# A change to a kernel

A Trainium2 kernel in Tile for eight cores. Each change is traced through the code before it is run; then its result is given, and at the end why.

## The inputs

From the reference program:

~~~python
D_MODEL = 1024
BATCH = 1
SEQ = 512
DEPTH = 1
D_RNN = D_MODEL
RNN_HEADS = 8
RNN_HEAD_DIM = D_RNN // RNN_HEADS
RNN_CONV_WIDTH = 4
RGLRU_C = 8.0
D_CONV = D_MODEL
CONF_KERNEL = 31
D_FF = ((8 * D_MODEL // 3 + 127) // 128) * 128
N_BRANCH = 2
N_SUBLAYER = 3
FFN_RES_WEIGHT = 0.5
DEEPNORM_ALPHA = (2.0 * DEPTH) ** 0.25
DEEPNORM_BETA = (8.0 * DEPTH) ** -0.25
LN_EPS = 1e-5
IN_SPLITS = (D_RNN, 2 * D_RNN, 2 * D_RNN + 2 * D_CONV, 2 * D_RNN + 2 * D_CONV + D_MODEL)
D_IN = 2 * D_RNN + 2 * D_CONV + N_BRANCH * D_MODEL
kernel_name = "hybrid_rglru_conformer_deepnorm_adaln"
_first_inputs = setup_float32
_narrow_inputs = setup_float32
~~~

The reference program's inputs, by name, type and shape, before any split over the cores:

~~~text
x: bfloat16 [1, 512, 1024]
c: bfloat16 [1, 1024]
ada_w: bfloat16 [1024, 9216]
ada_b: bfloat16 [9216]
ffn1_w_gate: bfloat16 [1024, 2816]
ffn1_w_up: bfloat16 [1024, 2816]
ffn1_w_down: bfloat16 [2816, 1024]
ln1_g: bfloat16 [1024]
ln1_b: bfloat16 [1024]
w_in: bfloat16 [1024, 6144]
rnn_conv_w: bfloat16 [4, 1024]
rnn_conv_b: bfloat16 [1024]
rglru_w_r: bfloat16 [8, 128, 128]
rglru_b_r: bfloat16 [1024]
rglru_w_i: bfloat16 [8, 128, 128]
rglru_b_i: bfloat16 [1024]
rglru_lambda: bfloat16 [1024]
rnn_w_proj: bfloat16 [1024, 1024]
conf_dw_w: bfloat16 [31, 1024]
conf_dw_b: bfloat16 [1024]
conf_ln_g: bfloat16 [1024]
conf_ln_b: bfloat16 [1024]
conf_w_proj: bfloat16 [1024, 1024]
mix_w_out: bfloat16 [1024, 1024]
ln2_g: bfloat16 [1024]
ln2_b: bfloat16 [1024]
ffn2_w_gate: bfloat16 [1024, 2816]
ffn2_w_up: bfloat16 [1024, 2816]
ffn2_w_down: bfloat16 [2816, 1024]
ln3_g: bfloat16 [1024]
ln3_b: bfloat16 [1024]
~~~

## The kernel

This version passes the check below. Parts that the changes do not touch are left out, as marked.

~~~python
import concourse.bass as bass
from concourse import mybir
from concourse.masks import make_identity
BF = mybir.dt.bfloat16
F32 = mybir.dt.float32
I32 = mybir.dt.int32
ACT = mybir.ActivationFunctionType
OP = mybir.AluOpType
ALPHA = 2.0 ** 0.25
EPS = 1e-5
S8 = ("core_a", "core_b", "hbm")
G8 = [list(range(8))]
FT = [(0, 128), (128, 128), (256, 96)]
MAGIC = 1596981248.0
RS2, RS1, RS0 = 0.44611375, -1.38829149 / 0.44611375, 1.94222284 / 0.44611375
NH = 2
HS = 256
OWN = 32
LEAD = {"u1_half": (96.360, 95.814), "ffn1": (94.828, 382.124), "u2": (429.501, 36.255), "conf_branch": (31.891, 12.412), "conf_norm": (39.357, 6.330), "rnn_branch": (40.851, 7.308), "branch_gates": (7.332, -283.811), "mix": (54.940, 217.356), "u3": (-192.894, 442.922), "ffn2": (354.951, 299.254), "f": (-211.675, -72.145), "finish": (283.075, 89.233)}
def input_shard_spec():
    col, row, vec = (None, S8), (S8, None), (S8,)
    return {
        "c": (None, S8),
        "ada_w": row,
        "ffn1_w_gate": col, "ffn1_w_up": col, "ffn1_w_down": row,
        "ffn2_w_gate": col, "ffn2_w_up": col, "ffn2_w_down": row,
        "rnn_w_proj": col, "conf_w_proj": col, "mix_w_out": row,
        "rnn_conv_w": col, "conf_dw_w": col,
        "rnn_conv_b": vec, "rglru_b_r": vec, "rglru_b_i": vec, "rglru_lambda": vec, "conf_dw_b": vec,
        "rglru_w_r": (S8, None, None), "rglru_w_i": (S8, None, None),
    }
class Op:
    __slots__ = ("eng", "dur", "fn", "deps", "lat", "banks", "n", "prio", "start", "succ", "inst", "left", "ready", "lead", "done")
    def __init__(self, eng, dur, fn, deps, lat, banks, n):
        self.eng, self.dur, self.fn, self.deps, self.lat, self.banks, self.n = eng, dur, fn, deps, lat, banks, n
        self.start, self.succ, self.inst, self.lead = None, [], None, 0.0
class Plan:
    LAT = {"PE": 0.2, "V": 0.13, "A": 0.15, "GP": 0.15, "SP": 0.65, "DMA": 0.36}
    def __init__(self, banks):
        self.ops, self.last_w, self.readers, self.free, self.lead = [], {}, {}, banks, 0.0
    def op(self, eng, dur, fn, r=(), w=(), ps=(), lat=None, deps=()):
        d = set(deps)
        for k in r:
            if k in self.last_w:
                d.add(self.last_w[k])
        for k in w:
            if k in self.last_w:
                d.add(self.last_w[k])
            d.update(self.readers.get(k, ()))
        o = Op(eng, dur, fn, d, self.LAT[eng] if lat is None else lat, ps, len(self.ops))
        for p in ps:
            p.users.append(o)
        for k in r:
            self.readers.setdefault(k, []).append(o)
        for k in w:
            self.last_w[k] = o
            self.readers[k] = []
        o.lead = self.lead
        self.ops.append(o)
        return o
# ... lines 61 to 107 left out
    def __init__(self, make):
        self.make, self.tile, self.users, self.left = make, None, [], None
    def __getitem__(self, i):
        if self.tile is None:
            self.tile = self.make()
        return self.tile[i]
def kernel(tc, ins, outs):
    nc = tc.nc
    V, A, PE, GP, SP = nc.vector, nc.scalar, nc.tensor, nc.gpsimd, nc.sync
# ... lines 117 to 119 left out
    op = plan.op
    def bc_in(ap, n):
        return ap.unsqueeze(2).to_broadcast([ap.shape[0], ap.shape[1], n])
    def bc_mid(ap, n):
        return ap.unsqueeze(1).to_broadcast([ap.shape[0], n, ap.shape[1]])
    def after(i, to):
        tc.add_manual_dep(i.ins, to.ins.name,
                          mybir.DependencyInfo(mybir.DependencyClass.Sync, mybir.DependencyReason.DATA), reason="load throttle")
# ... lines 128 to 133 left out
    ):
        def ps(dt=F32):
            return Lazy(lambda: pp.tile([128, 512 if dt is F32 else 1024], dt, name="ps", tag="ps"))
        def tmp(n, shape=(128, 8, OWN), dt=F32, pool=None):
            return Lazy(lambda: (pool or wp).tile(list(shape), dt, name=n, tag=n))
        FULL = [128, 8, 8, OWN]
        RV = {}
        for n, shp, dt in [("m0", [128, 8, 16], F32), ("m1", [128, 8, 8], F32), ("mr", [128, 8, 48], F32)]:
            RV[n] = cp.tile(shp, dt, name="rv_" + n)
        for h in range(NH):
            for n in ("y", "u2", "za", "hs", "o", "u3", "z", "f"):
                RV[f"{n}{h}"] = cp.tile([128, 8, HS] if n == "za" else FULL, BF, name=f"rv_{n}{h}")
            RV[f"hb{h}"] = cp.tile([128, 8, OWN], BF, name=f"rv_hb{h}")
        with tc.collective(replica_groups=G8, shared_outs=[t[:] for t in RV.values()], sems=len(RV)) as cc:
            sem = dict(zip(RV, cc.sems))
            def bcast(n, src, r, us=1.456, **kw):
                def fn():
                    inc = cc.remote_dma_broadcast_einops(RV[n][:], src(), remote_sem=sem[n], **kw)
                    g.inst = cc.last_trigger
                    cc.wait_inc(sem[n], inc, acquire=[RV[n][:]])
                g = op("GP", 0.05, fn, r=r, w=[("sent", n)], lat=0.37)
                g.done = op("DMA", us, None, r=[("sent", n)], w=[("rv", n)])
                return g
            def a2a(n, src, r, f="a b", **kw):
                return bcast(n, src, r, rearrange=f"R p S {f} -> S p R {f}", **kw)
            def gather(n, src, r, f="d i", **kw):
                return bcast(n, src, r, repeat=f"R p {f} -> S p R {f}", **kw)
            recent = []
            def load(o, i, us, w, eng="SP", window=0, gate=(), deps=()):
                plan.lead = 0.0
                held = [recent[-window]] if 0 < window <= len(recent) else []
                def fn():
                    a.inst = {"SP": SP, "A": A, "GP": GP}[eng].dma_start(out=o(), in_=i)
                    for x in [*held, *gate]:
                        after(a.inst, x.inst)
                a = op(eng, 0.44, fn, deps=[*(x.done for x in gate), *deps, *(plan.last_w[("dma", id(x))] for x in held)], w=[("queue", eng)], lat=1.2 if eng == "GP" else 0.65)
                op("DMA", us, None, w=[("dma", id(a)), *w], deps=[a], lat=0.9)
                if window:
                    recent.append(a)
                return a
            c_sb = cp.tile([128, 1], BF, name="c_sb")
            adab = cp.tile([72, 128], BF, name="adab")
            sc_c = cp.tile([128, 1], BF, name="sc_c")
            lam = cp.tile([128, 1], BF, name="lam")
# ... lines 178 to 181 left out
            ada = Lazy(lambda: cp.tile([128, 9216], BF, name="ada", tag="big0"))
            load(lambda: ada[:, 0:1024], ins["ada_w"][:, 0:1024], 0.8, [("ada", 0)])
            load(lambda: ada[:, 1024:2048], ins["ada_w"][:, 1024:2048], 0.8, [("ada", 5)])
            xr = Lazy(lambda: cp.tile([128, 4, 1024], BF, name="xr", tag="big1"))
            xv = ins["x"][0].rearrange("(t p) d -> p t d", p=128)
            load(lambda: xr[:, 0:2, :], xv[:, 0:2, :], 1.59, [("xr", 0)])
            ident = cp.tile([128, 128], BF, name="ident")
            op("GP", 1.2, lambda: make_identity(nc, ident[:]), w=["ident"])
            vec = cp.tile([64, 128], BF, name="vec")
            own = cp.tile([40, 128], BF, name="own")
            op("V", 0.06, lambda: V.memset(own[:], 0.0), w=["own"])
            sp = cp.tile([128, 5], F32, name="sp")
            c4 = cp.tile([128, 2], F32, name="c4")
            def softplus_a():
                A.activation(sp[:, 0:1], lam[:], ACT.Abs)
                A.activation(sp[:, 1:2], sp[:, 0:1], ACT.Exp, scale=-1.0)
                A.activation(sp[:, 2:3], sp[:, 1:2], ACT.Ln, bias=1.0)
            def softplus_v():
                V.tensor_scalar(sp[:, 3:4], lam[:], -1.0, 0.0, OP.mult, OP.max)
                V.tensor_tensor(c4[:, 0:1], sp[:, 2:3], sp[:, 3:4], OP.add)
                V.tensor_scalar(c4[:, 1:2], c4[:, 0:1], 4.0, None, OP.mult)
                V.tensor_scalar(c4[:, 0:1], c4[:, 0:1], -4.0, None, OP.mult)
            op("A", 3.0, softplus_a, r=["lam"], w=["sp", "acts"])
            ones = cp.tile([128, 128], BF, name="ones")
            xbuf = cp.tile([128, 3 + 512], BF, name="xbuf")
            gbuf = cp.tile([128, 30 + 512], BF, name="gbuf")
            warm = cp.tile([128, 512], BF, name="warm")
            def memsets():
                V.memset(warm[:], 0.0)
                V.memset(ones[:], 1.0 / 1024.0)
                V.memset(xbuf[:, 0:3], 0.0)
                V.memset(gbuf[:, 0:30], 0.0)
            op("V", 0.5, memsets, w=["ones", "warm", ("xbuf", -1), ("gbuf", -1)])
            op("V", 0.8, softplus_v, r=["sp", "lam"], w=["c4"])
            mod = cp.tile([128, 72], F32, name="mod")
            adabT = cp.tile([128, 72], F32, name="adabT")
            ownT = cp.tile([128, 40], F32, name="ownT")
            vT = cp.tile([128, 64], F32, name="vT")
            def ada_send(n, lo, hi, r):
                pm = ps()
                mp = cp.tile([128, hi - lo], F32, name=f"mp{n}")
                n_ = (hi - lo) // len(r)
                for q, a in enumerate(range(lo, hi, n_)):
                    def mm(a=a):
                        for g in range(a, a + n_):
                            PE.matmul(pm[:, g - lo:g - lo + 1], lhsT=ada[:, g * 128:(g + 1) * 128], rhs=sc_c[:], start=True, stop=True)
                    op("PE", 0.027 * n_, mm, r=["sc_c", ("ada", r[q])], w=[pm], ps=[pm])
                op("V", 0.1, lambda: V.tensor_copy(mp[:], pm[:, 0:hi - lo]), r=[pm], w=[("mp", n)], ps=[pm])
                return gather(n, lambda: mp[:], [("mp", n)], "f", us=0.01 * (hi - lo))
            def ada_recv(n, lo, hi):
                def fn():
                    V.tensor_reduce(mod[:, lo:hi], RV[n][:].rearrange("p r f -> p f r"), mybir.AxisListType.X, OP.add)
                    V.tensor_tensor(mod[:, lo:hi], mod[:, lo:hi], adabT[:, lo:hi], OP.add)
                op("V", 0.6, fn, r=[("rv", n), "adabT"], w=[("mod", n)])
            def modc(k):
                return mod[:, 8 * k:8 * k + 8]
            w1 = {}
            def ffn_tiles(i):
                return (Lazy(lambda: cp.tile([128, 8, 352], BF, name=f"wg{i}", tag="wg")),
                        Lazy(lambda: cp.tile([128, 8, 352], BF, name=f"wu{i}", tag="wu")),
                        Lazy(lambda: cp.tile([128, 3, 1024], BF, name=f"wd{i}", tag="wd")))
            def load_gu(i, w, s, ks, **kw):
                v = ins["ffn%d_w_%s" % (i, ("gate", "up")[s])].rearrange("(k p) m -> p k m", p=128)
                sl = slice(ks[0], ks[-1] + 1)
                load(lambda: w[s][:, sl, :], v[:, sl, :], 0.27 * len(ks), [("w", s, k) for k in ks], **kw)
            def load_down(i, w, **kw):
                v = ins[f"ffn{i}_w_down"]
                load(lambda: w[2][:, 0:2, :], v[0:256, :].rearrange("(k p) m -> p k m", p=128), 1.56, [("w", 2, 0)], **kw)
                load(lambda: w[2][:96, 2, :], v[256:352, :], 0.6, [("w", 2, 1)], **kw)
# ... lines 251 to 257 left out
            load_gu(1, w1, 1, range(4, 8), **ev)
            load(lambda: ada[:, 2048:3072], ins["ada_w"][:, 2048:3072], 0.8, [("ada", 4)], **ev)
            load_down(1, w1, **ev)
            load(lambda: xr[:, 2:4, :], xv[:, 2:4, :], 1.59, [("xr", 1)], **ev)
            for q in range(3):
                cols = slice(3072 + 2048 * q, 5120 + 2048 * q)
                load(lambda cols=cols: ada[:, cols], ins["ada_w"][:, cols], 1.59, [("ada", 1 + q)], **ev)
            xo = cp.tile([64, 1024], BF, name="xo")
            for h in range(NH):
                load(lambda h=h: xo[32 * h:32 * h + 32, :], ins["x"][0, bass.ds(pid * OWN + h * HS, OWN), :], 0.2, [("xo", h)], gate=[m0])
            for i, n in enumerate(["ln1_g", "ln1_b", "ln2_g", "ln2_b", "ln3_g", "ln3_b", "conf_ln_g", "conf_ln_b"]):
                load(lambda i=i: vec[8 * i:8 * i + 8, :], ins[n].rearrange("(k p) -> k p", p=128), 0.02, [("vec", i)], eng="GP", deps=[m0])
            load(lambda: own[0:4, :], ins["rnn_conv_w"][:, :], 0.02, [("own", 0)], eng="A", deps=[plan.last_w["own"], m0])
            load(lambda: own[4:35, :], ins["conf_dw_w"][:, :], 0.02, [("own", 1)], eng="A", deps=[plan.last_w["own"], m0])
            for i, n in [(0, "rnn_conv_b"), (1, "rglru_b_r"), (2, "rglru_b_i"), (4, "conf_dw_b")]:
                load(lambda i=i: own[35 + i:36 + i, :], ins[n].rearrange("(o p) -> o p", o=1), 0.02, [("own", 2 + i)], eng="A", deps=[plan.last_w["own"], m0])
            KO = tuple(range(8))
            U1 = Lazy(lambda: cp.tile([128, 8, 512], BF, name="U1", tag="U1"))
            sc1p = cp.tile([128, 8], F32, name="sc1p")
            gains = cp.tile([128, 24], F32, name="gains")
            idle = ip.tile([128, 512], F32, name="idle")
            def keep_warm(us):
                for _ in range(int(us / 0.131)):
                    PE.matmul(idle[:, 0:256], lhsT=warm[:, 0:128], rhs=warm[:, 0:256], start=True, stop=True)
            def vec_T(src, o, rows, cols, r, w):
                p = ps(BF)
                op("PE", 0.12, lambda: PE.transpose(p[:, 0:rows], src, ident[0:rows, 0:rows]), r=["ident", *r], w=[p], ps=[p])
                op("V", 0.14, lambda: V.tensor_copy(o, p[:, 0:rows]), r=[p], w=[w], ps=[p])
            def u1_half(h):
                plan.lead = LEAD["u1_half"][h]
                for q in range(2):
                    pt = ps(BF)
                    for dd in range(4):
                        def tr(dd=dd, pt=pt, q=q):
                            for t in range(2):
                                PE.transpose(pt[:, dd * 256 + t * 128:dd * 256 + t * 128 + 128],
                                             xr[:, 2 * h + t, (2 * dd + q) * 128:(2 * dd + q + 1) * 128], ident[:])
                        op("PE", 0.16, tr, r=["ident", ("xr", h)], w=[pt], ps=[pt])
                    for dd in range(4):
                        d = 2 * dd + q
                        def mv(d=d, dd=dd, pt=pt, q=q):
                            o, i = U1[:, d, h * HS:(h + 1) * HS], pt[:, dd * 256:(dd + 1) * 256]
                            if q == 0:
                                V.tensor_scalar(o, i, sc1p[:, d:d + 1], mod[:, d:d + 1], OP.mult, OP.add)
                            else:
                                A.activation(o, i, ACT.Identity, scale=sc1p[:, d:d + 1], bias=mod[:, d:d + 1])
                        op("VA"[q], (0.32, 0.45)[q], mv, r=[pt, "sc1p"], w=[("U", h, d)], ps=[pt])
            vec_T(adab[:], adabT[:], 72, 0, ["adab"], "adabT")
            ada_recv("m0", 0, 16)
            op("V", 0.07, lambda: V.tensor_scalar(sc1p[:], modc(1), 1.0, None, OP.add), r=[("mod", "m0")], w=["sc1p"])
            u1_half(0)
            vec_T(own[:], ownT[:], 40, 0, ["own", *(("own", i) for i in (0, 1, 2, 3, 4, 6))], "ownT")
            diag = cp.tile([128, 35, 128], BF, name="diag")
            for j in range(35):
                def dg(j=j):
                    if j < 4:
                        GP.tensor_scalar(diag[:, j, :], ident[:], ownT[:, j:j + 1], None, OP.mult)
                    else:
                        GP.tensor_scalar(diag[:, j, :], ident[:], ownT[:, j:j + 1], 0.5, OP.mult, OP.mult)
                op("GP", 0.35, dg, r=["ident", "ownT"], w=[("diag", j)])
            hb_ri = cp.tile([128, 2], F32, name="hb_ri")
            op("V", 0.07, lambda: V.tensor_scalar(hb_ri[:], ownT[:, 36:38], 0.5, None, OP.mult), r=["ownT"], w=["hb_ri"])
            def evict(i, o, p, gain, r, w, ps_):
                if i % 2 == 0:
                    op("V", 0.39, lambda: V.tensor_scalar(o(), p(), gain(), None, OP.mult), r=r, w=w, ps=ps_)
                else:
                    op("A", 0.36, lambda: A.activation(o(), p(), ACT.Identity, scale=gain()), r=r, w=w, ps=ps_)
            def chunks(n, size):
                return [range(i, min(i + size, n)) for i in range(0, n, size)]
            def contract(p, pairs, keys, size=4, cost=0.131, m=128, n=HS, also=()):
                last = len(pairs) - 1
                for c in chunks(len(pairs), size):
                    def mm(c=c):
                        for i in c:
                            a, b = pairs[i]()
                            PE.matmul(p[:m, 0:n], lhsT=a, rhs=b, start=i == 0, stop=i == last)
                    op("PE", cost * len(c), mm, r=[k for i in c for k in keys[i]], w=[p], ps=[p, *also] if c[0] == 0 else [p])
            def ffn_up(w, rhs, key, h):
                h_sb = tmp("h_sb", (128, 3, HS), BF)
                for j, (o, m) in enumerate(FT):
                    pg, pu = ps(), ps()
                    for s, p in ((0, pg), (1, pu)):
                        contract(p, [lambda k=k, s=s, o=o, m=m: (w[s][:, k, o:o + m], rhs(k)) for k in KO],
                                 [[("w", s, k), key(k)] for k in KO], m=m, size=2 if j == 0 and h == 0 else 4, also=[pu] if s == 0 else ())
                    sg = tmp("sg", (128, HS))
                    op("A", 0.28, lambda pg=pg, sg=sg, m=m: A.activation(sg[:m], pg[:m, 0:HS], ACT.Silu), r=[pg], w=[sg], ps=[pg])
                    op("V", 0.34, lambda pu=pu, sg=sg, m=m, j=j: V.tensor_tensor(h_sb[:m, j, :], sg[:m], pu[:m, 0:HS], OP.mult),
                       r=[sg, pu], w=[(h_sb, j)], ps=[pu])
                return h_sb
            def ffn_down(w, h_sb, gain, gkey, ysend, key, extra=()):
                for d2 in range(4):
                    pd = ps()
                    for j, (o, m) in enumerate(FT):
                        def mm(j=j, m=m, d2=d2, pd=pd):
                            for dd in range(2):
                                d = 2 * d2 + dd
                                PE.matmul(pd[:, dd * HS:(dd + 1) * HS], lhsT=w[2][:m, j, d * 128:(d + 1) * 128],
                                          rhs=h_sb[:m, j, :], start=j == 0 and dd == 0, stop=j == 2 and dd == 1)
                        op("PE", 0.262, mm, r=[("w", 2, j // 2), (h_sb, j)], w=[pd], ps=[pd])
                    for dd in range(2):
                        d = 2 * d2 + dd
                        evict(d2, lambda d=d: ysend[:, :, d, :],
                              lambda pd=pd, dd=dd: pd[:, dd * HS:(dd + 1) * HS].rearrange("p (s i) -> p s i", s=8),
                              lambda d=d: gain[:, d:d + 1], [pd, gkey], [(key, d), *extra], [pd])
                return [(key, d) for d in range(8)]
            def norm(t, tb, rt, rtb, banks):
                sq, st = tmp("sq", dt=BF), ps()
                n4, xc = tmp("n4", (128, 5, OWN)), tmp("xc")
                op("A", 0.28, lambda: A.activation(sq[:], t(), ACT.Square), r=rt, w=[sq], ps=banks)
                def stat(src, o):
                    for d in range(8):
                        PE.matmul(st[:, o:o + OWN], lhsT=ones[:], rhs=src()[:, d, :], start=d == 0, stop=d == 7)
                op("PE", 0.22, lambda: stat(tb, 0), r=["ones", *rtb], w=[st], ps=[st])
                op("PE", 0.22, lambda: stat(lambda: sq[:], OWN), r=["ones", sq], w=[st], ps=[st])
                v, y, a, b, mean = ((lambda i=i: n4[:, i, :]) for i in range(5))
                def first():
                    A.activation(a(), st[:, 0:OWN], ACT.Square)
                    A.copy(mean(), st[:, 0:OWN])
                op("A", 0.18, first, r=[st], w=[(n4, 2), (n4, 4)], ps=[st])
                op("V", 0.11, lambda: V.scalar_tensor_tensor(v(), st[:, OWN:2 * OWN], EPS, a(), OP.add, OP.subtract), r=[st, (n4, 2)], w=[(n4, 0)], ps=[st])
                op("V", 0.335, lambda: V.tensor_tensor(xc[:], t(), bc_mid(mean(), 8), OP.subtract), r=[(n4, 4), *rt], w=[xc], ps=banks)
                op("V", 0.09, lambda: V.tensor_scalar(v(), v(), 0.5 * EPS, None, OP.max), r=[(n4, 0)], w=[(n4, 0)])
                op("V", 0.09, lambda: V.tensor_scalar(y().bitcast(I32), v().bitcast(I32), -0.5, MAGIC, OP.mult, OP.add), r=[(n4, 0)], w=[(n4, 1)])
                op("V", 0.1, lambda: V.tensor_tensor(a(), y(), y(), OP.mult), r=[(n4, 1)], w=[(n4, 2)])
                op("V", 0.1, lambda: V.tensor_tensor(b(), a(), v(), OP.mult), r=[(n4, 0), (n4, 2)], w=[(n4, 3)])
                op("V", 0.1, lambda: V.scalar_tensor_tensor(a(), b(), RS1, b(), OP.add, OP.mult), r=[(n4, 3)], w=[(n4, 2)])
                op("V", 0.1, lambda: V.scalar_tensor_tensor(y(), a(), RS0, y(), OP.add, OP.mult), r=[(n4, 2)], w=[(n4, 1)])
                return xc, n4
            def affine(o, xc, n4, g, b, coef, w, tag, eng="V"):
                z = tmp("aff" + tag)
                E, us = {"V": (V, 0.335), "GP": (GP, 0.61)}[eng]
                op(eng, us, lambda: E.tensor_tensor(z[:], xc[:], bc_in(g(), OWN), OP.mult), r=[xc, coef], w=[z])
                op(eng, us, lambda: E.tensor_tensor(z[:], z[:], bc_mid(n4[:, 1, :], 8), OP.mult), r=[z, (n4, 1)], w=[z])
                op(eng, us, lambda: E.tensor_tensor(o(), z[:], bc_in(b(), OWN), OP.add), r=[z, coef], w=w)
            xa = [cp.tile([128, 8, OWN], F32, name=f"xa{h}") for h in range(NH)]
            xhl = [cp.tile([128, 2, 8, OWN], BF, name=f"xhl{h}") for h in range(NH)]
            def split(h):
                op("A", 0.28, lambda: A.copy(xhl[h][:, 0], xa[h][:]), r=[("xa", h)], w=[("xh", h)])
                op("GP", 0.61, lambda: GP.tensor_tensor(xhl[h][:, 1], xa[h][:], xhl[h][:, 0], OP.subtract), r=[("xa", h), ("xh", h)], w=[("xl", h)])
            def post(h, src, n, a_, b_, coef, ag_=None, ab_=None):
                plan.lead = LEAD[n][h]
                recv, pr = RV[src], ps()
                def old():
                    for i in range(2):
                        PE.matmul(pr[:, 0:256], lhsT=ident[:], rhs=xhl[h][:, i].rearrange("p d i -> p (d i)"), start=i == 0, stop=False)
                op("PE", 0.262, old, r=["ident", ("xh", h), ("xl", h)], w=[pr], ps=[pr])
                def acc():
                    for r in range(8):
                        PE.matmul(pr[:, 0:256], lhsT=ident[:], rhs=recv[:, r, :, :].rearrange("p d i -> p (d i)"), start=False, stop=r == 7)
# ... lines 407 to 409 left out
                op("V", 0.335, lambda: V.tensor_copy(tb[:], t()), r=[pr], w=[tb], ps=[pr])
                xc, n4 = norm(t, lambda: tb[:], [pr], [tb], [pr])
                u = cp.tile([128, 8, OWN], BF, name=f"{n}s{h}")
                affine(lambda: u[:], xc, n4, a_, b_, coef, [("us", n, h)], "a")
                if ag_ is not None:
                    g = gather(f"{n}{h}", lambda: u[:], [("us", n, h)])
                    affine(lambda: xa[h][:], xc, n4, ag_, ab_, coef, [("xa", h)], "b", "GP")
                    split(h)
                else:
                    g = bcast(f"{n}{h}", lambda: u[:], [("us", n, h)], repeat="R p d i -> S p d R i")
                return g
            co = cp.tile([128, 88], F32, name="co")
            A1, B1, AG, AB, A2, B2, AG2, AB2, CG, CB, G3 = ((lambda i=i: co[:, 8 * i:8 * i + 8]) for i in range(11))
            lnv = {n: (lambda i=i: vT[:, 8 * i:8 * i + 8]) for i, n in enumerate(["g1", "b1", "g2", "b2", "g3", "b3", "cg", "cb"])}
            def ffn1(h, ysend):
                plan.lead = LEAD["ffn1"][h]
                hh = ffn_up(w1, lambda k: U1[:, k, h * HS:(h + 1) * HS], lambda k: ("U", h, k), h)
                r = ffn_down(w1, hh, gains, "g1", ysend, ("ys", h))
                return a2a(f"y{h}", lambda: ysend[:], r)
            ysend = [cp.tile(FULL, BF, name=f"ys{h}") for h in range(NH)]
            ada_send("m1", 16, 24, [4])
            ada_recv("m1", 16, 24)
            op("V", 0.07, lambda: V.tensor_scalar(gains[:, 0:8], modc(2), 0.5, 0.5, OP.mult, OP.add), r=[("mod", "m1")], w=["g1"])
            ada_send("mr", 24, 72, [1, 2, 3])
            y0 = ffn1(0, ysend[0])
            px = ps(BF)
            def xo_T():
                for d in range(8):
                    PE.transpose(px[:, d * 64:(d + 1) * 64], xo[:, d * 128:(d + 1) * 128], ident[0:64, 0:64])
            op("PE", 0.4, xo_T, r=["ident", ("xo", 0), ("xo", 1)], w=[px], ps=[px])
            for h in range(NH):
                op("V", 0.33, lambda h=h: V.tensor_scalar(xa[h][:], px[:, 0:512].rearrange("p (d h i) -> p h d i", d=8, h=2)[:, h], ALPHA, None, OP.mult),
# ... lines 442 to 445 left out
            tmp8 = cp.tile([128, 16], F32, name="tmp8")
            def coefs(i):
                sh, sc, g, b, a_, b_, ag_, ab_ = [(3, 4, "g1", "b1", A1, B1, AG, AB), (6, 7, "g2", "b2", A2, B2, AG2, AB2)][i]
                s = tmp8[:, 8 * i:8 * i + 8]
                V.tensor_scalar(s, modc(sc), 1.0, None, OP.add)
                V.scalar_tensor_tensor(a_(), lnv[g](), RS2, s, OP.mult, OP.mult)
                V.tensor_tensor(b_(), lnv[b](), s, OP.mult)
                V.tensor_tensor(b_(), b_(), modc(sh), OP.add)
                V.tensor_scalar(ag_(), lnv[g](), ALPHA * RS2, None, OP.mult)
                V.tensor_scalar(ab_(), lnv[b](), ALPHA, None, OP.mult)
                if i == 1:
                    V.tensor_scalar(CG(), lnv["cg"](), 0.5 * RS2, None, OP.mult)
                    V.tensor_scalar(G3(), lnv["g3"](), RS2, None, OP.mult)
                    V.tensor_scalar(CB(), lnv["cb"](), 0.5, None, OP.mult)
                    V.tensor_scalar(gains[:, 8:16], modc(5), 0.5, 0.5, OP.mult, OP.add)
                    V.tensor_scalar(gains[:, 16:24], modc(8), 0.5, 0.5, OP.mult, OP.add)
            op("V", 0.6, lambda: coefs(0), r=["vT", ("mod", "mr")], w=["co1"])
            op("V", 1.0, lambda: coefs(1), r=["vT", ("mod", "mr")], w=["co2"])
            win = cp.tile([128, 6, 8, 128], BF, name="win")
            wri = cp.tile([128, 2, 128], BF, name="wri")
            def load_win(j, gate):
                load(lambda: win[:, j, :, :], ins["w_in"][:, bass.ds(pid * 128 + j * 1024, 128)].rearrange("(k p) m -> p k m", p=128),
                     1.456, [("win", j)], window=3, gate=gate)
            load_win(3, [y0])
            load_win(2, [y0])
            load_win(0, [y0])
            for i, n in enumerate(["rglru_w_r", "rglru_w_i"]):
                load(lambda i=i: wri[:, i, :], ins[n][0], 0.18, [("wri", i)], gate=[y0])
            load_win(1, [y0])
            u20 = post(0, "y0", "u2", A1, B1, "co1", AG, AB)
            u1_half(1)
            y1 = ffn1(1, ysend[1])
            load_win(4, [u20])
            load_win(5, [y1])
            def load_proj(n, gate):
                t = cp.tile([128, 8, 128], BF, name=n + "_sb")
                load(lambda: t[:], ins[n].rearrange("(k p) m -> p k m", p=128), 1.456, [n], window=3, gate=gate)
                return t
            wrn = load_proj("rnn_w_proj", [y1])
            wcf = load_proj("conf_w_proj", [y1])
            wmx = cp.tile([128, 1024], BF, name="wmx")
            load(lambda: wmx[:], ins["mix_w_out"][:, :], 0.76, ["wmx"], window=3, gate=[y1])
            hprev = [None]
            gates_sb = Lazy(lambda: cp.tile([128, 2, 2 * HS], F32, name="gates", tag="big0"))
            osend = Lazy(lambda: cp.tile([128, 2] + FULL[1:], BF, name="osend", tag="big1"))
            zsend = Lazy(lambda: cp.tile([128, 2] + FULL[1:], BF, name="zsend", tag="U1"))
            def proj(h, j, p):
                U = RV[f"u2{h}"]
                contract(p, [lambda k=k: (win[:, j, k, :], U[:, :, k, :]) for k in range(8)], [[("win", j), ("rv", f"u2{h}")]] * 8)
            def conf_branch(h):
                plan.lead = LEAD["conf_branch"][h]
                lo = h * HS
                p2, p2b = ps(), ps()
                proj(h, 3, p2)
                proj(h, 2, p2b)
                tb_ = tmp("tcb", (128, HS), pool=w1p)
                op("A", 0.28, lambda: A.activation(tb_[:], p2[:, 0:HS], ACT.Tanh, scale=0.5), r=[p2], w=[tb_], ps=[p2])
                op("V", 0.335, lambda: V.scalar_tensor_tensor(gbuf[:, 30 + lo:30 + lo + HS], tb_[:], 1.0, p2b[:, 0:HS], OP.add, OP.mult),
                   r=[tb_, p2b], w=[("gbuf", h)], ps=[p2b])
                p4 = ps()
                contract(p4, [lambda j=j: (diag[:, 4 + j, :], gbuf[:, lo + j:lo + j + HS]) for j in range(31)],
                         [[("diag", 4 + j), ("gbuf", h), ("gbuf", h - 1)] for j in range(31)], size=4)
                hb = cp.tile([128, 8, OWN], BF, name=f"hb{h}")
                op("A", 0.36, lambda: A.activation(hb[:], p4[:, 0:HS].rearrange("p (s i) -> p s i", s=8), ACT.Identity, bias=ownT[:, 39:40]),
                   r=[p4], w=[("hb", h)], ps=[p4])
                return a2a(f"hb{h}", lambda: hb[:], [("hb", h)], "f", us=0.18)
            def rnn_branch(h):
                plan.lead = LEAD["rnn_branch"][h]
                lo = h * HS
                p1, pc = ps(), ps()
                proj(h, 0, p1)
                op("A", 0.28, lambda: A.copy(xbuf[:, 3 + lo:3 + lo + HS], p1[:, 0:HS]), r=[p1], w=[("xbuf", h)], ps=[p1])
                contract(pc, [lambda j=j: (diag[:, j, :], xbuf[:, lo + j:lo + j + HS]) for j in range(4)],
                         [[("diag", j), ("xbuf", h), ("xbuf", h - 1)] for j in range(4)])
                xc, tr, ti, a, mt, a2, g2 = (tmp(n, (128, HS), pool=w1p) for n in ("xcv", "tr", "ti", "a", "mt", "a2", "g2"))
                xcb = tmp("xcb", (128, HS), BF, w1p)
                op("A", 0.36, lambda: A.activation(xcb[:], pc[:, 0:HS], ACT.Identity, bias=ownT[:, 35:36]), r=[pc], w=[xcb], ps=[pc])
                op("V", 0.39, lambda: V.tensor_scalar(xc[:], pc[:, 0:HS], ownT[:, 35:36], None, OP.add), r=[pc], w=[xc], ps=[pc])
                p3, p3b = ps(), ps()
                contract(p3, [lambda: (wri[:, 0, :], xcb[:])], [[xcb, ("wri", 0)]])
                contract(p3b, [lambda: (wri[:, 1, :], xcb[:])], [[xcb, ("wri", 1)]])
                op("A", 0.36, lambda: A.activation(tr[:], p3[:, 0:HS], ACT.Tanh, scale=0.5, bias=hb_ri[:, 0:1]), r=[p3, "hb_ri"], w=[tr], ps=[p3])
                op("A", 0.49, lambda: A.activation(mt[:], tr[:], ACT.Tanh, scale=c4[:, 1:2], bias=c4[:, 1:2]), r=[tr, "c4"], w=[mt])
                op("A", 0.49, lambda: A.activation(a[:], tr[:], ACT.Exp, scale=c4[:, 0:1], bias=c4[:, 0:1]), r=[tr, "c4"], w=[a])
                op("A", 0.36, lambda: A.activation(ti[:], p3b[:, 0:HS], ACT.Tanh, scale=0.5, bias=hb_ri[:, 1:2]), r=[p3b, "hb_ri"], w=[ti], ps=[p3b])
                op("V", 0.335, lambda: V.tensor_tensor(a2[:], a[:], a[:], OP.mult), r=[a], w=[a2])
                op("V", 0.335, lambda: V.scalar_tensor_tensor(a2[:], a2[:], 1.0, mt[:], OP.add, OP.mult), r=[a2, mt], w=[a2])
                op("V", 0.335, lambda: V.scalar_tensor_tensor(ti[:], ti[:], 1.0, xc[:], OP.add, OP.mult), r=[ti, xc], w=[ti, xc])
                op("V", 0.3, lambda: V.tensor_scalar(a2[:], a2[:], 1e-30, None, OP.max), r=[a2], w=[a2])
                op("V", 0.3, lambda: V.tensor_scalar(tr[:].bitcast(I32), a2[:].bitcast(I32), -0.5, MAGIC, OP.mult, OP.add), r=[a2], w=[tr])
                op("V", 0.335, lambda: V.tensor_tensor(xc[:], tr[:], tr[:], OP.mult), r=[tr], w=[xc])
                op("V", 0.335, lambda: V.tensor_tensor(mt[:], xc[:], a2[:], OP.mult), r=[xc, a2], w=[mt])
                op("V", 0.335, lambda: V.scalar_tensor_tensor(xc[:], mt[:], RS1, mt[:], OP.add, OP.mult), r=[mt], w=[xc])
                op("V", 0.335, lambda: V.scalar_tensor_tensor(tr[:], xc[:], RS0, tr[:], OP.add, OP.mult), r=[xc, tr], w=[tr])
                op("V", 0.335, lambda: V.tensor_tensor(a2[:], a2[:], tr[:], OP.mult), r=[tr, a2], w=[a2])
                op("V", 0.335, lambda: V.scalar_tensor_tensor(ti[:], a2[:], 0.5 * RS2, ti[:], OP.mult, OP.mult), r=[a2, ti], w=[ti])
                hr = cp.tile([128, HS], F32, name=f"hr{h}")
                prev = hprev[0]
                op("V", 0.58, lambda: V.tensor_tensor_scan(hr[:], a[:], ti[:], 0.0 if h == 0 else prev[:, HS - 1:HS], OP.mult, OP.add),
                   r=[a, ti, ("hr", h - 1)], w=[("hr", h)])
                hprev[0] = hr
                p5 = ps()
                proj(h, 1, p5)
                op("A", 0.28, lambda: A.activation(g2[:], p5[:, 0:HS], ACT.Square), r=[p5], w=[g2], ps=[p5])
                op("V", 0.335, lambda: V.scalar_tensor_tensor(g2[:], g2[:], 1.0 / 0.044715, p5[:, 0:HS], OP.add, OP.mult), r=[g2, p5], w=[g2], ps=[p5])
                op("A", 0.31, lambda: A.activation(g2[:], g2[:], ACT.Tanh, scale=0.7978845608028654 * 0.044715), r=[g2], w=[g2])
                op("V", 0.335, lambda: V.scalar_tensor_tensor(g2[:], g2[:], 1.0, p5[:, 0:HS], OP.add, OP.mult), r=[g2, p5], w=[g2], ps=[p5])
                za = cp.tile([128, HS], BF, name=f"za{h}")
                op("V", 0.335, lambda: V.scalar_tensor_tensor(za[:], g2[:], 0.5, hr[:], OP.mult, OP.mult), r=[g2, ("hr", h)], w=[("za", h)])
                return gather(f"za{h}", lambda: za[:], [("za", h)], "f")
            def branch_gates(h):
                plan.lead = LEAD["branch_gates"][h]
                p6 = [ps(), ps()]
                for q in range(2):
                    proj(h, 4 + q, p6[q])
                    op("A", 0.28, lambda q=q: A.activation(gates_sb[:, h, q * HS:(q + 1) * HS], p6[q][:, 0:HS], ACT.Tanh, scale=0.5),
                       r=[p6[q]], w=[("gates", h, q), *(("ada", i) for i in range(6))], ps=[p6[q]])
            def conf_norm(h):
                plan.lead = LEAD["conf_norm"][h]
                hb = RV[f"hb{h}"]
                key = ("rv", f"hb{h}")
                xc, n4 = norm(lambda: hb[:], lambda: hb, [key], [key], [])
                z, tz = tmp("z", pool=w1p), tmp("tz", pool=w1p)
                affine(lambda: z[:], xc, n4, CG, CB, "co2", [z], "a")
                op("A", 0.31, lambda: A.activation(tz[:], z[:], ACT.Tanh), r=[z], w=[tz])
                hs = cp.tile([128, 8, OWN], BF, name=f"hs{h}")
                op("V", 0.335, lambda: V.scalar_tensor_tensor(hs[:], tz[:], 1.0, z[:], OP.add, OP.mult), r=[tz, z], w=[("hs", h)])
                return gather(f"hs{h}", lambda: hs[:], [("hs", h)])
            def mix(h):
                plan.lead = LEAD["mix"][h]
                Z, H = RV[f"za{h}"], RV[f"hs{h}"]
                pa, pb = ps(), ps()
                contract(pa, [lambda k=k: (wrn[:, k, :], Z[:, k, :]) for k in range(8)], [["rnn_w_proj", ("rv", f"za{h}")]] * 8)
                contract(pb, [lambda k=k: (wcf[:, k, :], H[:, :, k, :]) for k in range(8)], [["conf_w_proj", ("rv", f"hs{h}")]] * 8)
                ma, mb = tmp("ma", (128, HS), pool=w1p), tmp("mb", (128, HS), pool=w1p)
                mg = tmp("mg", (128, HS), BF, w1p)
                for q, (m_, p) in enumerate([(ma, pa), (mb, pb)]):
                    op("V", 0.335, lambda q=q, m_=m_, p=p: V.scalar_tensor_tensor(m_[:], gates_sb[:, h, q * HS:(q + 1) * HS], 1.0, p[:, 0:HS], OP.add, OP.mult),
                       r=[p, ("gates", h, q)], w=[m_], ps=[p])
                op("V", 0.335, lambda: V.tensor_tensor(mg[:], ma[:], mb[:], OP.add), r=[ma, mb], w=[mg])
                for d2 in range(4):
                    po = ps()
                    def mm(d2=d2, po=po):
                        for dd in range(2):
                            d = 2 * d2 + dd
                            PE.matmul(po[:, dd * HS:(dd + 1) * HS], lhsT=wmx[:, d * 128:(d + 1) * 128], rhs=mg[:], start=dd == 0, stop=dd == 1)
                    op("PE", 0.262, mm, r=["wmx", mg], w=[po], ps=[po])
                    for dd in range(2):
                        d = 2 * d2 + dd
                        evict(d2, lambda d=d: osend[:, h][:, :, d, :],
                              lambda po=po, dd=dd: po[:, dd * HS:(dd + 1) * HS].rearrange("p (s i) -> p s i", s=8),
                              lambda d=d: gains[:, 8 + d:9 + d], [po, "co2"], [("os", h, d), ("xr", 0), ("xr", 1)] if h == 0 else [("os", h, d)], [po])
                return a2a(f"o{h}", lambda: osend[:, h], [("os", h, d) for d in range(8)])
            def ffn2(h):
                plan.lead = LEAD["ffn2"][h]
                U = RV[f"u3{h}"]
                hh = ffn_up(w2, lambda k: U[:, :, k, :], lambda k: ("rv", f"u3{h}"), 2)
                extra = [("U", a, b) for a in range(2) for b in range(8)] if h == 0 else []
                r = ffn_down(w2, hh, gains[:, 16:24], "co2", Lazy(lambda: zsend[:, h]), ("zs", h), extra)
                return a2a(f"z{h}", lambda: zsend[:, h], r)
            def finish(h):
                plan.lead = LEAD["finish"][h]
                O = RV[f"f{h}"]
                for t in range(2):
                    ob = tmp("ob", (128, 1024), BF)
                    for q in range(2):
                        pt = ps(BF)
                        def tr(q=q, pt=pt, t=t):
                            for d in range(4):
                                PE.transpose(pt[:, d * 128:(d + 1) * 128], O[:, 4 * q + d, 4 * t:4 * t + 4, :].rearrange("p r i -> p (r i)"), ident[:])
                        op("PE", 0.3, tr, r=["ident", ("rv", f"f{h}")], w=[pt], ps=[pt])
                        if q == 0:
                            op("V", 0.5, lambda ob=ob, pt=pt: V.tensor_copy(ob[:, 0:512], pt[:, 0:512]), r=[pt], w=[(ob, q)], ps=[pt])
                        else:
                            op("A", 0.5, lambda ob=ob, pt=pt: A.copy(ob[:, 512:1024], pt[:, 0:512]), r=[pt], w=[(ob, q)], ps=[pt])
                    r0 = h * HS + t * 128
                    op("SP", 0.4, lambda ob=ob, r0=r0: SP.dma_start(out=out[0, r0:r0 + 128, :], in_=ob[:]), r=[(ob, 0), (ob, 1)], w=[("out", h, t)])
# ... lines 623 to 656 left out
~~~

## The check

Each version is built for the chip and then run in the instruction-level simulator with its race detector on. The run must end, and the outputs must be finite and agree with the reference within bounds. A version can fail by a data race, a semaphore race, a deadlock, NaN or inf, wrong values, a read of memory that it has not written, or a refusal by the build. The simulator fills memory that was never written with NaN and refuses most reads of bytes that still belong to an earlier tile. Tile gives a tile its slot at its first write; tiles of one tag take their slots in the order in which the code first writes them, while other ready work may be reordered; a deadlock over slots is found when the kernel is built. The race detector takes semaphore waits and drains, with what follows from them, as order. Queue order serves between TensorE's matmuls and transposes, except in the row-tile case below; on another engine it does not order a compute instruction's write after an earlier compute instruction's read, whatever the distance. It also counts as data races, when nothing orders them, two engines on one PSUM bank and 32-partition quadrant, reads included; two matmuls from different row tiles of one tiling mode into one bank and quadrant; and two Pool instructions in which different Q7 cores both read or both write the same 16 partitions, the cores being counted from each operand's start partition. A wait on an engine's compute instruction covers its earlier compute instructions. Most reads of SBUF or PSUM bytes last written under another tensor's name are refused, padding included.

## Change 1, to the kernel above

~~~diff
--- before.py
+++ after.py
@@ -204,13 +204,13 @@
             op("A", 3.0, softplus_a, r=["lam"], w=["sp", "acts"])
             ones = cp.tile([128, 128], BF, name="ones")
             xbuf = cp.tile([128, 3 + 512], BF, name="xbuf")
-            gbuf = cp.tile([128, 30 + 512], BF, name="gbuf")
+            gbuf = cp.tile([128, 4, 8 + 128], BF, name="gbuf")
             warm = cp.tile([128, 512], BF, name="warm")
             def memsets():
                 V.memset(warm[:], 0.0)
                 V.memset(ones[:], 1.0 / 1024.0)
                 V.memset(xbuf[:, 0:3], 0.0)
-                V.memset(gbuf[:, 0:30], 0.0)
+                V.memset(gbuf[:, :, 0:8], 0.0)
             op("V", 0.5, memsets, w=["ones", "warm", ("xbuf", -1), ("gbuf", -1)])
             op("V", 0.8, softplus_v, r=["sp", "lam"], w=["c4"])
             mod = cp.tile([128, 72], F32, name="mod")
@@ -307,14 +307,40 @@
             op("V", 0.07, lambda: V.tensor_scalar(sc1p[:], modc(1), 1.0, None, OP.add), r=[("mod", "m0")], w=["sc1p"])
             u1_half(0)
             vec_T(own[:], ownT[:], 40, 0, ["own", *(("own", i) for i in (0, 1, 2, 3, 4, 6))], "ownT")
-            diag = cp.tile([128, 35, 128], BF, name="diag")
-            for j in range(35):
-                def dg(j=j):
-                    if j < 4:
-                        GP.tensor_scalar(diag[:, j, :], ident[:], ownT[:, j:j + 1], None, OP.mult)
-                    else:
-                        GP.tensor_scalar(diag[:, j, :], ident[:], ownT[:, j:j + 1], 0.5, OP.mult, OP.mult)
-                op("GP", 0.35, dg, r=["ident", "ownT"], w=[("diag", j)])
+            diag = cp.tile([128, 4, 128], BF, name="diag")
+            for j in range(4):
+                op("GP", 0.35, lambda j=j: GP.tensor_scalar(diag[:, j, :], ident[:], ownT[:, j:j + 1], None, OP.mult), r=["ident", "ownT"], w=[("diag", j)])
+            shiftI = cp.tile([128, 4, 224], BF, name="shiftI")
+            wpad = cp.tile([128, 40], BF, name="wpad")
+            dup = cp.tile([128, 32], BF, name="dup")
+            tap = cp.tile([128, 4, 40], F32, name="tap")
+            big0 = Lazy(lambda: cp.tile([128, 9216], BF, name="big0", tag="big0"))
+            def gates_sb(h, q):
+                return big0[:, 1024 * h + 512 * q:1024 * h + 512 * (q + 1)].bitcast(F32)
+            def cw(g):
+                return big0[:, 4608 + 1152 * g:4608 + 1152 * (g + 1)].rearrange("p (f c) -> p f c", c=32)
+            def shifted():
+                GP.memset(shiftI[:], 0.0)
+                GP.tensor_copy(shiftI[:, :, 96:128], ident[:].rearrange("p (g c) -> p g c", g=4))
+            op("GP", 1.2, shifted, r=["ident"], w=["shiftI"])
+            def move(o, g):
+                return shiftI[:, g, 96 - 32 * o:224 - 32 * o]
+            def taps_v():
+                V.memset(wpad[:], 0.0)
+                V.tensor_scalar(wpad[:, 5:36], ownT[:, 4:35], 0.5, None, OP.mult)
+                V.tensor_copy(wpad[:, 39:40], ownT[:, 39:40])
+                with nc.allow_low_precision("one term of each sum is not zero"):
+                    V.tensor_reduce(dup[:], ident[:].rearrange("p (s c) -> p c s", s=4), mybir.AxisListType.X, OP.add)
+            op("V", 0.4, taps_v, r=["ownT", "ident"], w=["wpad", "dup"])
+            ptap = ps()
+            def taps_mm():
+                for g in range(4):
+                    for s_ in range(4):
+                        for e in range(4):
+                            PE.matmul(ptap[:, 40 * g + e:40 * g + e + 33:4], lhsT=move(s_, g), rhs=wpad[:, 3 + s_ - e:3 + s_ - e + 33:4], start=s_ == 0 and e == 0, stop=False)
+                        PE.matmul(ptap[:, 40 * g + 36:40 * g + 37], lhsT=move(s_, g), rhs=wpad[:, 39:40], start=False, stop=s_ == 3)
+            op("PE", 2.2, taps_mm, r=["wpad", "shiftI"], w=[ptap], ps=[ptap])
+            op("V", 0.25, lambda: V.tensor_copy(tap[:, :, 0:37], ptap[:, 0:160].rearrange("p (g f) -> p g f", g=4)[:, :, 0:37]), r=[ptap], w=["tap"], ps=[ptap])
             hb_ri = cp.tile([128, 2], F32, name="hb_ri")
             op("V", 0.07, lambda: V.tensor_scalar(hb_ri[:], ownT[:, 36:38], 0.5, None, OP.mult), r=["ownT"], w=["hb_ri"])
             def evict(i, o, p, gain, r, w, ps_):
@@ -461,6 +487,8 @@
                     V.tensor_scalar(gains[:, 16:24], modc(8), 0.5, 0.5, OP.mult, OP.add)
             op("V", 0.6, lambda: coefs(0), r=["vT", ("mod", "mr")], w=["co1"])
             op("V", 1.0, lambda: coefs(1), r=["vT", ("mod", "mr")], w=["co2"])
+            for g in range(4):
+                op("GP", 2.5, lambda g=g: GP.tensor_tensor(cw(g), bc_mid(dup[:], 36), bc_in(tap[:, g, 0:36], 32), OP.mult), r=["dup", "tap"], w=[("cw", g), *(("ada", i) for i in range(6))])
             win = cp.tile([128, 6, 8, 128], BF, name="win")
             wri = cp.tile([128, 2, 128], BF, name="wri")
             def load_win(j, gate):
@@ -486,7 +514,6 @@
             wmx = cp.tile([128, 1024], BF, name="wmx")
             load(lambda: wmx[:], ins["mix_w_out"][:, :], 0.76, ["wmx"], window=3, gate=[y1])
             hprev = [None]
-            gates_sb = Lazy(lambda: cp.tile([128, 2, 2 * HS], F32, name="gates", tag="big0"))
             osend = Lazy(lambda: cp.tile([128, 2] + FULL[1:], BF, name="osend", tag="big1"))
             zsend = Lazy(lambda: cp.tile([128, 2] + FULL[1:], BF, name="zsend", tag="U1"))
             def proj(h, j, p):
@@ -500,14 +527,35 @@
                 proj(h, 2, p2b)
                 tb_ = tmp("tcb", (128, HS), pool=w1p)
                 op("A", 0.28, lambda: A.activation(tb_[:], p2[:, 0:HS], ACT.Tanh, scale=0.5), r=[p2], w=[tb_], ps=[p2])
-                op("V", 0.335, lambda: V.scalar_tensor_tensor(gbuf[:, 30 + lo:30 + lo + HS], tb_[:], 1.0, p2b[:, 0:HS], OP.add, OP.mult),
-                   r=[tb_, p2b], w=[("gbuf", h)], ps=[p2b])
-                p4 = ps()
-                contract(p4, [lambda j=j: (diag[:, 4 + j, :], gbuf[:, lo + j:lo + j + HS]) for j in range(31)],
-                         [[("diag", 4 + j), ("gbuf", h), ("gbuf", h - 1)] for j in range(31)], size=4)
+                gl = tmp("gl", (128, 4, HS // 4), BF, w1p)
+                op("V", 0.335, lambda: V.scalar_tensor_tensor(gl[:].rearrange("p s n -> p n s"), tb_[:].rearrange("p (n s) -> p n s", s=4), 1.0,
+                                                              p2b[:, 0:HS].rearrange("p (n s) -> p n s", s=4), OP.add, OP.mult),
+                   r=[tb_, p2b], w=[gl], ps=[p2b])
+                pg, p4, pf = ps(), ps(), ps()
+                B = HS // 4
+                def split_mm():
+                    for g in range(4):
+                        for s_ in range(4):
+                            PE.matmul(pg[:, g * B:(g + 1) * B], lhsT=move(s_, g), rhs=gl[:, s_, :], start=s_ == 0, stop=s_ == 3)
+                op("PE", 0.53, split_mm, r=["shiftI", gl], w=[pg], ps=[pg])
+                op("A", 0.28, lambda: A.copy(gbuf[:, :, 8 + h * B:8 + (h + 1) * B], pg[:, 0:HS].rearrange("p (g n) -> p g n", g=4)), r=[pg], w=[("gbuf", h)], ps=[pg])
+                for g in range(4):
+                    def conv(g=g):
+                        for m in range(9):
+                            PE.matmul(p4[:, g * B:(g + 1) * B], lhsT=cw(g)[:, 4 * m:4 * m + 4, :].rearrange("p e c -> p (e c)"),
+                                      rhs=gbuf[:, g, h * B + m:h * B + m + B], start=m == 0, stop=m == 8)
+                    op("PE", 0.3, conv, r=[("cw", g), ("gbuf", h), ("gbuf", h - 1)], w=[p4], ps=[p4])
+                hbp = tmp("hbp", (128, 4, B), BF, w1p)
+                op("V", 0.335, lambda: V.tensor_tensor(hbp[:], p4[:, 0:HS].rearrange("p (g n) -> p g n", g=4), bc_in(tap[:, :, 36], B), OP.add),
+                   r=[p4, "tap"], w=[hbp], ps=[p4])
+                def merge_mm():
+                    for e in range(4):
+                        for g in range(4):
+                            PE.matmul(pf[:, e * B:(e + 1) * B], lhsT=move(g, e), rhs=hbp[:, g, :], start=g == 0, stop=g == 3)
+                op("PE", 0.53, merge_mm, r=["shiftI", hbp], w=[pf], ps=[pf])
                 hb = cp.tile([128, 8, OWN], BF, name=f"hb{h}")
-                op("A", 0.36, lambda: A.activation(hb[:], p4[:, 0:HS].rearrange("p (s i) -> p s i", s=8), ACT.Identity, bias=ownT[:, 39:40]),
-                   r=[p4], w=[("hb", h)], ps=[p4])
+                op("A", 0.28, lambda: A.copy(hb[:].rearrange("p r (n e) -> p (r n) e", e=4), pf[:, 0:HS].rearrange("p (e n) -> p n e", e=4)),
+                   r=[pf], w=[("hb", h)], ps=[pf])
                 return a2a(f"hb{h}", lambda: hb[:], [("hb", h)], "f", us=0.18)
             def rnn_branch(h):
                 plan.lead = LEAD["rnn_branch"][h]
@@ -558,7 +606,7 @@
                 p6 = [ps(), ps()]
                 for q in range(2):
                     proj(h, 4 + q, p6[q])
-                    op("A", 0.28, lambda q=q: A.activation(gates_sb[:, h, q * HS:(q + 1) * HS], p6[q][:, 0:HS], ACT.Tanh, scale=0.5),
+                    op("A", 0.28, lambda q=q: A.activation(gates_sb(h, q), p6[q][:, 0:HS], ACT.Tanh, scale=0.5),
                        r=[p6[q]], w=[("gates", h, q), *(("ada", i) for i in range(6))], ps=[p6[q]])
             def conf_norm(h):
                 plan.lead = LEAD["conf_norm"][h]
@@ -580,7 +628,7 @@
                 ma, mb = tmp("ma", (128, HS), pool=w1p), tmp("mb", (128, HS), pool=w1p)
                 mg = tmp("mg", (128, HS), BF, w1p)
                 for q, (m_, p) in enumerate([(ma, pa), (mb, pb)]):
-                    op("V", 0.335, lambda q=q, m_=m_, p=p: V.scalar_tensor_tensor(m_[:], gates_sb[:, h, q * HS:(q + 1) * HS], 1.0, p[:, 0:HS], OP.add, OP.mult),
+                    op("V", 0.335, lambda q=q, m_=m_, p=p: V.scalar_tensor_tensor(m_[:], gates_sb(h, q), 1.0, p[:, 0:HS], OP.add, OP.mult),
                        r=[p, ("gates", h, q)], w=[m_], ps=[p])
                 op("V", 0.335, lambda: V.tensor_tensor(mg[:], ma[:], mb[:], OP.add), r=[ma, mb], w=[mg])
                 for d2 in range(4):
~~~

### Trace

1. Hunks in order.
- `gbuf` goes from [128, 542] to [128, 4, 136] BF, and its zeroed part becomes `gbuf[:, :, 0:8]`.
- `diag` shrinks to 4 blocks. New names are `shiftI`, `wpad`, `dup`, `tap`, `big0` (tag big0), `gates_sb(h, q)`, `cw(g)`, `move`, and one PSUM tile `ptap`.
- Four Pool ops build `cw(g)` after `coefs`.
- The Lazy `gates_sb` is removed.
- `conf_branch` gets `gl` and `hbp` (pool w1p) and PSUM tiles `pg`, `p4`, `pf`.
- `branch_gates` and `mix` call `gates_sb(h, q)`.

2. What does `move(o, g)` select? `shifted` zeroes `shiftI` and copies `ident` so that `shiftI[32g+c, g, 96+c] = 1`. The slice `96 - 32 * o:224 - 32 * o` puts that one at column 32o+c. So as lhsT it carries input partition 32g+c to output partition 32o+c and gives zeros elsewhere. For o=0 the slice is 96:224, and for o=3 it is 0:128, both inside 224 and fully written by the memset.

3. Are the tap indices right? The old convolution is out(t) = sum over j of w_j x(t-30+j). In the new layout, partition 32s+c of `gbuf[:, g, 8+n]` must hold channel 32g+c at time 4n+s. The conv reads column `h * B + m + n`, which is time 4(n+m-8)+s, for output time 4n+e. Hence j = 4m+s-e-2. `wpad[:, 5:36]` holds 0.5·w_j at 5+j, so the wanted column is 4m+s-e+3. The code's `wpad[:, 3 + s_ - e:3 + s_ - e + 33:4]` is exactly that for m = 0..8.
 - s=0, e=3: columns 0, 4, ..., 32.
 - s=3, e=0: columns 6, ..., 38.
 - s=e=1, m=4: column 19, j=14, and 16+1-1-2 = 14.
 Columns 0–4 and 36–38 are zero from the memset, and the bias column 39 is never reached by taps. Nine input columns match nine outputs.

4. Do the accumulation flags in `taps_mm` spoil each other, since all g share one bank? The Trainium skill's PSUM page says that a first matmul clears the written bits of the whole bank over the written quadrants, but not the data. For g=0, the s=0, e=0 matmul clears; e=1, 2, 3 and column 36 then find clear bits and overwrite; s=1..3 add. The g=1 start clears the bits of finished g=0 columns, whose data stays and gets no further addition. Strided outputs set only their own columns. Each s adds zeros outside its own 32 partitions, so the sum is exact. Largest column is 156. Columns 37–39 of each group are never written, and the evacuation takes `[:, :, 0:37]`, so no unwritten PSUM is read.

5. `tap` is [128, 4, 40] F32 with columns 37–39 unwritten. Its readers are `tap[:, g, 0:36]` and `tap[:, :, 36]`, so the gap is not touched.

6. `dup` reduces `p (s c) -> p c s` over s, giving dup[32s+c, c'] = 1 when c equals c'. The BF output of an add reduction could be refused as low precision; `with nc.allow_low_precision(...)` encloses it. `cw(g)` is then dup times tap, both [128, 36, 32] after broadcast, into 1152 BF columns. It is on Pool with SBUF operands only, which is legal. The lhsT `[:, 4 * m:4 * m + 4, :]` flattens contiguously to 128 columns (e c), so output partition 32e+c receives channel c of the group. This matches step 3.

7. Can `big0` take the slot while `ada` is still read? The cw op writes keys `("ada", i)` for i in 0..5, so it depends on the readers registered so far. `ada_send("mr", 24, 72, [1, 2, 3])` and `ada_send("m1", 16, 24, [4])` come earlier in the text, and keys 0 and 5 belong to the first columns, 0:2048, sent for m0. `ada_recv("m0", 0, 16)` is printed earlier still, although its send lies in omitted lines. Every ada reader is thus put before the first big0 write. A cycle would need an ada matmul to wait on something behind cw on Pool. Those matmuls need `sc_c` and loads; a load gated on m0 waits on a Pool op that precedes cw through this same dependency chain. No cycle shows.

8. Do the gates and cw overlap inside big0? Gates take BF columns 0..2047 (h=1, q=1: 1536:2048, 256 F32). cw takes 4608..9215, ending exactly at 9216. The regions are disjoint and under one tile name. The F32 view starts on multiples of 1024 bytes, so it is aligned. The only builder question is `.bitcast(F32)` from a 2-byte type. The printed uses are F32 to I32, so width change is not shown there; the shapes are consistent if the last dimension halves.

9. `gl`: output viewed as [128, 64, 4], inputs `(n s) -> p n s` likewise; VectorE has one PSUM tensor input, `p2b`, and `tb_` in SBUF. `split_mm` fills `pg[32s+c, gB+n]` from gl[32g+c, s, n], four complete groups of four. `A.copy` moves it to `gbuf[:, :, 8 + h * B:...]`: columns 8..71 for h=0, 72..135 for h=1.

10. Does conv read unwritten gbuf? For h=0, m=0 reads 0..63 (zeros in 0..7), m=8 reads 8..71. For h=1, m=0 reads 64..127, m=8 reads 72..135. Keys `("gbuf", h)` and `("gbuf", h - 1)` cover the writers, with -1 the memset. Dropping to 8 columns of history is enough, since 8 blocks are 32 time steps and 30 are needed.

11. Bias and merge: `hbp` adds `tap[:, :, 36]` over B. Partition 32s+c of that column holds the bias of channel 32g+c for every s, because the column-36 matmul runs for all four s. The old bias was unscaled, and so is `wpad[:, 39:40]`. `move(g, e)` takes partition 32e+c to 32g+c, column eB+n. The final copy reads `(e n) -> p n e` into hb as `(r n) e`, so time 4(8r+n)+e lands at r, 4n+e. The layout is restored. BF rounding occurs at the same places as before, because moves by ones and zeros are exact.

12. Banks: `pg`, `p4`, `pf` and `ptap` each get their own tile. No op holds one while waiting to obtain another in a loop: each tile's remaining users need only data already in progress. The planner's bank code is left out, so its exact order is not judged. `gl` and `hbp` for h=1 follow the second exchange, far behind h=0.

13. Space: 31·256 = 7936 bytes leave `diag`. Added are 1792+80+64+640+4, plus 512 for each buffer of `gl` and `hbp`. The total falls for ordinary buffer counts.

14. Weighing: no wrong index, unwritten read or unordered access was found. The riskiest new access is the cw write into the ada slot, closed by `*(("ada", i) for i in range(6))` in its write list. What remains is the widening bitcast and the unseen scheduling lines. The forecast is a pass.

Verdict before the run: it passes the check (chance of passing: 85 in 100).

### Result

The version passed the check.

## Why change 1 passed

A near version was refused by the build:

~~~text
ValueError: Not enough space for pool "work1" with 14 kb per partition, max_allocated=0 in MemoryType.SB. There was 12 kb per partition left
Pool allocated at kernel.py:159
~~~

From that version to this one (the hunks that bear on the fault; 3 others are left out):

~~~diff
--- before.py
+++ after.py
@@ -315,5 +315,9 @@
             dup = cp.tile([128, 32], BF, name="dup")
             tap = cp.tile([128, 4, 40], F32, name="tap")
-            cw = cp.tile([128, 4, 36, 32], BF, name="cw")
+            big0 = Lazy(lambda: cp.tile([128, 9216], BF, name="big0", tag="big0"))
+            def gates_sb(h, q):
+                return big0[:, 1024 * h + 512 * q:1024 * h + 512 * (q + 1)].bitcast(F32)
+            def cw(g):
+                return big0[:, 4608 + 1152 * g:4608 + 1152 * (g + 1)].rearrange("p (f c) -> p f c", c=32)
             def shifted():
                 GP.memset(shiftI[:], 0.0)
@@ -338,6 +342,4 @@
             op("PE", 2.2, taps_mm, r=["wpad", "shiftI"], w=[ptap], ps=[ptap])
             op("V", 0.25, lambda: V.tensor_copy(tap[:, :, 0:37], ptap[:, 0:160].rearrange("p (g f) -> p g f", g=4)[:, :, 0:37]), r=[ptap], w=["tap"], ps=[ptap])
-            for g in range(4):
-                op("GP", 2.5, lambda g=g: GP.tensor_tensor(cw[:, g], bc_mid(dup[:], 36), bc_in(tap[:, g, 0:36], 32), OP.mult), r=["dup", "tap"], w=[("cw", g)])
             hb_ri = cp.tile([128, 2], F32, name="hb_ri")
             op("V", 0.07, lambda: V.tensor_scalar(hb_ri[:], ownT[:, 36:38], 0.5, None, OP.mult), r=["ownT"], w=["hb_ri"])
@@ -486,4 +488,6 @@
             op("V", 0.6, lambda: coefs(0), r=["vT", ("mod", "mr")], w=["co1"])
             op("V", 1.0, lambda: coefs(1), r=["vT", ("mod", "mr")], w=["co2"])
+            for g in range(4):
+                op("GP", 2.5, lambda g=g: GP.tensor_tensor(cw(g), bc_mid(dup[:], 36), bc_in(tap[:, g, 0:36], 32), OP.mult), r=["dup", "tap"], w=[("cw", g), *(("ada", i) for i in range(6))])
             win = cp.tile([128, 6, 8, 128], BF, name="win")
             wri = cp.tile([128, 2, 128], BF, name="wri")
@@ -511,5 +515,4 @@
             load(lambda: wmx[:], ins["mix_w_out"][:, :], 0.76, ["wmx"], window=3, gate=[y1])
             hprev = [None]
-            gates_sb = Lazy(lambda: cp.tile([128, 2, 2 * HS], F32, name="gates", tag="big0"))
             osend = Lazy(lambda: cp.tile([128, 2] + FULL[1:], BF, name="osend", tag="big1"))
             zsend = Lazy(lambda: cp.tile([128, 2] + FULL[1:], BF, name="zsend", tag="U1"))
~~~

The likeliest place to break was SBUF space. The block-diagonal weights `cw` take 4·36·32·2 = 9216 bytes per partition. The near version gave them a tile of their own, and the build refused it: pool `work1` wanted 14 kb and 12 kb was left. The printed `w1p` tags, at one buffer each, add up to 14336 bytes, which is that 14 kb; 1024 of them are the new `gl` and `hbp`. The rule comes from the message: a pool must fit in what earlier pools leave.

This version puts `cw(g)` inside `big0`, in the slot that `ada` sizes at 9216·2 = 18432 bytes. The slot was already paid for, so 9216 bytes come back, more than the shortage of about 2 kb. The gates use bytes 0 to 4095 and `cw` bytes 9216 to 18431, so nothing overlaps, and both sit under one tile name.

Sharing the slot calls for order after the `ada` matmuls. The printed plan gives it: the Pool op moved below `ada_send("mr", 24, 72, [1, 2, 3])` and writes `*(("ada", i) for i in range(6))`. No run of a version without those keys is shown.

The phase split itself holds: tap j = 4m+s-e-2 falls on `wpad` column 4m+s-e+3, zeros fill the rest, and the 8 zero columns of `gbuf` cover 32 steps where 30 are needed.

On a chip. No chip run of this version is shown, and a pass in the simulator leaves that open.

The trace in hindsight. The forecast was right. Step 13 decides the case that the near version fails: 7936 bytes leave `diag`, about 2600 are added, plus 1024 for `gl` and `hbp` at one buffer, so the total falls by about 4300; a separate `cw` of 9216 would have raised it by about 4900. The trace did not add that `cw` costs nothing new in step 13, but step 8 places it inside `big0`. Step 7 closes the slot order by the `ada` keys; its part on keys 0 and 5 rests on left-out lines, as does step 12 on bank order. The result settles the doubt over the widening `.bitcast(F32)`, which the build accepts.

To carry over. When a change adds a large table near the SBUF limit, add up the pool bytes. If the table is put into the slot of a dead tile, check that its first write is planned after every reader of that tile and that the parts in the slot do not overlap.
